# A change to a kernel

A Trainium2 kernel in raw Bass. Each change is traced through the code before it is run; then its result is given, and at the end why.

## The inputs

From the reference program:

~~~python
D_MODEL = 1024
BATCH = 1
SEQ = 256
DEPTH = 2
GRID_W = 64
CTX_LEN = 256
N_EVEN = (DEPTH + 1) // 2
N_ODD = DEPTH // 2
EPS = 1e-6
ROPE_HEAD_DIM = 64
ROPE_FREQS = ROPE_HEAD_DIM // 4
ROPE_BASE = 10000.0
SC_WIDTH = D_MODEL // 2
DA_HEADS = 4
DA_HEAD_DIM = ROPE_HEAD_DIM
DA_V_DIM = 2 * DA_HEAD_DIM
DA_QK_WIDTH = DA_HEADS * 2 * DA_HEAD_DIM
DA_WIDTH = DA_HEADS * DA_V_DIM
Q_BLOCK = 128
EVEN_SPLITS = (SC_WIDTH, 2 * SC_WIDTH, 3 * SC_WIDTH, 3 * SC_WIDTH + DA_QK_WIDTH, 3 * SC_WIDTH + 2 * DA_QK_WIDTH)
EVEN_IN = 3 * SC_WIDTH + 2 * DA_QK_WIDTH + DA_WIDTH
EVEN_OUT = SC_WIDTH + DA_WIDTH
POOL_WINDOWS = (2, 4, 8, 16)
POOL_RADII = tuple(w // 2 for w in POOL_WINDOWS)
POOL_GROUPS = 4
POOL_WIDTH = D_MODEL // 2
POOL_GROUP_DIM = POOL_WIDTH // POOL_GROUPS
RET_HEADS = 4
RET_QK_DIM = ROPE_HEAD_DIM
RET_V_DIM = 2 * RET_QK_DIM
RET_QK_WIDTH = RET_HEADS * RET_QK_DIM
RET_WIDTH = RET_HEADS * RET_V_DIM
RET_CHUNK = 128
ODD_OUT = POOL_WIDTH + RET_WIDTH
CHUNK = 64
def setup_inputs(seed=0):
    out = dict(first_inputs(seed))
    for name, value in second_inputs(seed + 1).items():
        if name != "x":
            out[name + "_2"] = value
    return out
def setup_inputs(seed=0):
    import zlib
    import numpy as np
    out = dict(_drawn_inputs(seed))
    spreads = {}
    factors = {'da_q_norm': 8.0,
     'da_k_norm': 8.0,
     'da_lq1': 8.0,
     'da_lk1': 8.0,
     'da_lq2': 8.0,
     'da_lk2': 8.0,
     'da_subln_g': 5.304,
     'pool_scale': 5.709,
     'ret_gn_g': 8.0,
     'ffn_conv_b': 8.0,
     'gdn_norm_w_2': 8.0,
     'hgrn_lb_logits_2': 8.0,
     'hgrn_norm_w_2': 8.0,
     'gla_w_gk2_2': 3.185,
     'gla_b_gk_2': 8.0,
     'gla_norm_w_2': 22.282}
    for name, (base, spread) in spreads.items():
        noise = np.random.default_rng([zlib.crc32(name.encode()), seed]).standard_normal(out[name].shape)
        drawn = base * np.exp(spread * noise) if base else spread * noise
        out[name] = __import__('jax').numpy.asarray(drawn.astype(out[name].dtype))
    for name, factor in factors.items():
        out[name] = (out[name] * factor).astype(out[name].dtype)
    return out
~~~

## The kernel

This version passes the check below. Parts that the changes do not touch are left out, as marked.

~~~python
import math
from contextlib import ExitStack, contextmanager
import numpy as np
import concourse.bass as bass
from concourse import mybir
from concourse.alu_op_type import AluOpType as ALU
F32 = mybir.dt.float32
F32R = mybir.dt.float32r
U32 = mybir.dt.uint32
ACT = mybir.ActivationFunctionType
AX_X = mybir.AxisListType.X
P = 128
D = 1024
KC = D // P
# ... lines 15 to 22 left out
SLOTS = 4
AHEAD = SLOTS - 1
# ... lines 25 to 29 left out
HIDDEN_ORDER = list(range(3)) + [j for beside in HIDDEN_BESIDE for j in beside]
BANKS = 4
LEVELS = 7
SUB = 16
# ... lines 34 to 54 left out
def vector_columns():
    at, n = {}, 0
# ... lines 57 to 61 left out
    ):
        at[name] = n
        n += width
    return at, n
FIRST_CONSTS = ("ident", "halves", "swap", "rope_cos", "rope_sin", "tri")
LATER_CONSTS = ("pool_w", "w_ba", "level_mask", "w_gk", "w_gk2")
class Signal:
    def __init__(self, sem, ahead=0):
        self.sem, self.ahead, self.tally = sem, ahead, {}
    def _of(self, who):
        return self.tally.setdefault(who, [0, 0, None, 0])
    def _value(self, who):
        base, local, reg, per = self._of(who)
        return base + local if reg is None else reg * per + (base + local)
    def inc(self, by=1):
        self._of("sent")[1] += by
        return self.sem, by
    def sent(self):
        return self.sem, self._value("sent") + self.ahead
    def due(self, who, n=1):
        self._of(who)[1] += n
        return self.sem, self._value(who) + self.ahead
    def free(self, who, n=1):
        self._of(who)[1] += n
        return self.sem, self._value(who)
    def seen(self, who, back=0):
        return self.sem, self._value(who) + self.ahead - back
# ... lines 89 to 99 left out
def build(nc, a, out, stop=None):
    with ExitStack() as ctx:
# ... lines 102 to 106 left out
        def signal(name, ahead=0):
            s = Signal(ctx.enter_context(nc.semaphore(name)), ahead)
            signals.append(s)
            return s
        raw = sb("raw", [P, SLOTS, KC, P])
# ... lines 112 to 119 left out
        R = sb("R", [P, 8, 512])
        W = sb("W", [P, 8, 512])
        VC, NV = vector_columns()
# ... lines 123 to 179 left out
        hi_ready = signal("hi_ready")
        lo_ready = signal("lo_ready")
        gemm_out = signal("gemm_out")
# ... lines 183 to 289 left out
            return vec[:, VC[name] + i:VC[name] + i + n]
        plan = [("ev_in", 24, "split"), ("ev_out", 8, "split"), ("up0", 44, "split"),
                ("down0", WIDE + KC, "split"), ("od_in", 16, "split"), ("od_out", 8, "split"), ("up1", 44, "split"), ("down1", 24, "split")]
        for i, (mixer, n) in enumerate((("gdn0", 32), ("hgrn", 32), ("gla", 24), ("gdn1", 32))):
            plan += [(f"{mixer}_in", n, "split"), (f"{mixer}_out", 8, "split"), (f"up_2_{i}", 44, "split"), (f"down_2_{i}", 24, "split")]
        if stop:
            plan = plan[:[p[0] for p in plan].index(stop) + 1]
        runs, kinds = [], []
        for name, n, kind in plan:
            if kind == "split":
                if not kinds or kinds[-1] == "raw":
                    runs.append(0)
                runs[-1] += n
            kinds += [kind] * n
        first_of = {name: sum(p[1] for p in plan[:j]) for j, (name, _, _) in enumerate(plan)}
        LATE_IN = ("hgrn_in", "gla_in", "gdn1_in")
        FIRST_LATE = [first_of[name] for name in (*(f"up_2_{i}" for i in range(4)), *LATE_IN) if name in first_of]
# ... lines 307 to 313 stand in the diff
        OUT_ASIDE = {4: SLOTS + 3, 5: SLOTS + 4, 6: SLOTS, 7: SLOTS + 1}
        aside_of.update({first_of[f"{mixer}_out"] + t: w for mixer in ("od", "gdn0", "hgrn", "gla", "gdn1") if f"{mixer}_out" in first_of for t, w in OUT_ASIDE.items()})
        FIRST_ASIDE = SLOTS + 5
        aside_of.update({first_of[name] + u: FIRST_ASIDE + u for name in ("up0", "od_in") if name in first_of for u in range(AHEAD)})
        def like(z, of):
            return z.rearrange("p (r b) n -> p r b n", b=of.shape[2])
        def weights_at(w, part):
            if w < SLOTS:
                return (w_hi, w_lo)[part][:, w]
            if w < SLOTS + 2:
                return Rr[:, 2 * (w - SLOTS) + part]
            if w >= FIRST_ASIDE:
                r = 4 * (w - FIRST_ASIDE) + 2 * part + 2
                return Fs[:, r:r + 2, :].rearrange("p r (b n) -> p r b n", b=4)
            r = 8 * (w - SLOTS - 3) + 4 * part
            return Xs[:, r:r + 4, T:2 * T].rearrange("p r (b n) -> p r b n", b=2)
# ... lines 330 to 333 left out
        def _(sp):
            def mod_pair(g):
                sp.dma_start(mod_places[g], a["mod"].rearrange("(a m) p n -> m p a n", a=2)[g]).then_inc(*mod_first[g].inc(16))
            sp.dma_start(vec[:, :], a["vec"]).then_inc(*vec_in.inc(16))
            mod_pair(0)
            mod_pair(1)
            for g in range(2, KC):
                if g < 6:
                    rows = slice(2 * (g - 2), 2 * (g - 1))
                    sp.dma_start(X[:, rows, :], a["x"][:, rows, :]).then_inc(*x_in[g - 2].inc(16))
                mod_pair(g)
            start = 0
            for name, first, n, kind in [(name, *run, kind) for name, n, kind in plan for run in ORDER.get(name, ((0, n),))]:
                down = name.startswith("down")
                src = a[name]
                def load(chunk, part, slot, after):
                    if after is not None:
                        sp.wait_ge(after[0].sem, after[1])
                    blocks = PARTS[part] if down else KC
                    of = src[chunk] if isinstance(chunk, int) else src[bass.ds(chunk, 1)].rearrange("a p n -> p (a n)")
                    sp.dma_start(raw[:, slot, 0:blocks, :].rearrange("p k n -> p (k n)"),
                                 of[:, part * KC * P:(part * KC + blocks) * P]).then_inc(loaded[slot].sem, 16)
                def used(g):
                    if g < 0:
                        return None
                    return (gemm_out, g + 1) if kinds[g] == "raw" else (lo_ready, kinds[:g + 1].count("split"))
                if name == "down0":
                    for t in range(n):
                        by, count = used(start + t - SLOTS)
                        sp.wait_ge(by.sem, count)
                        if t < WIDE:
                            to, of = raw[:, t % SLOTS], src[:, :, t * P:(t + 1) * P].rearrange("m p n -> p m n")
                        else:
                            to = raw[:, t % SLOTS, 0:FC - WIDE, :].rearrange("p k n -> p (k n)")
                            of = src[t - WIDE, :, WIDE * P:FC * P]
                        sp.dma_start(to, of).then_inc(loaded[t % SLOTS].sem, 16)
                    start += n
                    continue
                if name in ("ev_in", "gdn0_in"):
                    for t in range(n):
                        load(even_chunk(t) if name == "ev_in" else gdn_chunk(t), 0, t % SLOTS, used(start + t - SLOTS))
                    start += n
                    continue
# ... lines 377 to 387 stand in the diff
                            for u in range(per):
                                by, count = used(start + per + u)
                                load(i * per + (first + 2 * per + u), 0, u, (by, i * per + count))
                    start += n
                    continue
                peel = 0 if start >= SLOTS and kinds[start - 1] == kinds[start] else per
                for t in range(peel):
                    load(t // 3 if down else first + t, t % 3 if down else 0, t % SLOTS, used(start + t - SLOTS))
                with sp.Fori(0, (n - peel) // per) as i:
                    for u in range(per):
                        g, t = start + peel + u - SLOTS, peel + u
                        by, count = used(g)
                        load(i * 4 + t // 3 if down else i * per + (first + t), t % 3 if down else 0, u % SLOTS, (by, i * per + count))
                start += n
            if stop is None:
                for rows in (slice(0, 2), slice(2, 4), slice(4, 6), slice(6, 7), slice(7, 8)):
                    sp.wait_ge(*final_made.due("sp", rows.stop - rows.start))
                    sp.dma_start(out[:, rows, :], X[:, rows, 0:T]).then_inc(*stored.inc(16))
                sp.wait_ge(*stored.sent())
# ... lines 407 to 435 left out
        def _(pool):
# ... lines 437 to 444 left out
            for i, s in enumerate(s for s in signals if s.ahead):
                nc.gpsimd.memset(credit[:, i:i + 1], 0.0).then_inc(s.sem, s.ahead)
            def load(t, u):
                pool.dma_start(mod_ring[u], (a["mod_later"][t] if isinstance(t, int) else a["mod_later"][bass.ds(t, 1)].rearrange("a p n -> p (a n)"))).then_inc(mod_loaded[u].sem, 16)
            pool.wait_ge(*mod_turned.due("pool", 4))
            pool.dma_start(M[:, :, :], a["c_rows"]).then_inc(*c_rows_in.inc(16))
            for u in range(4):
                load(u, u)
            for t in range(4, SHARED + 4):
                pool.wait_ge(*mod_used.due("pool"))
                load(t, t % 4)
            with repeat(pool, (MOD_LATER - SHARED - 4) // 4, (mod_used, "pool", 4)) as i:
                for u in range(4):
                    pool.wait_ge(*mod_used.due("pool"))
                    load(i * 4 + (u + SHARED + 4), u)
            pool.wait_ge(*mod_used.due("pool", 4))
            pool.dma_start(R[:, 0:6, :], a["tables"]).then_inc(*later_consts.inc(16))
            pool.dma_start(M[:, :, :], a["pool_mat"]).then_inc(*later_consts.inc(16))
            for n in LATER_CONSTS:
                pool.dma_start(to[n][:], a[n]).then_inc(*later_consts.inc(16))
            if "hgrn_in" in [p[0] for p in plan]:
                pool_levels(pool)
        class Ahead:
            def __init__(self, n):
                self.n, self.runs, self.left, self.at = n, list(runs), 0, 0
# ... lines 470 to 479 stand in the diff
                    slot = slot, aside_of.get(self.at + self.n, slot)
                self.at += 1
                self.left -= 1
                return slot
            def skip(self, n):
                self.at += n
                self.left -= n
        ahead = {"act": Ahead(SLOTS), "dve": Ahead(AHEAD)}
        def split_hi(act, slot, fresh=False):
            if slot is None:
                return
            slot, to = slot if isinstance(slot, tuple) else (slot, slot)
            act.wait_ge(*loaded[slot].due("act", 16))
            if not fresh and to < SLOTS:
                act.wait_ge(*gemm_out.seen("act"))
            hi = weights_at(to, 0)
            nc.scalar.activation(hi, raw[:, slot, 0:hi.shape[1]] if len(hi.shape) == 3 else like(raw[:, slot], hi), ACT.Identity).then_inc(*hi_ready.inc())
        def split_lo(dve, slot):
            if slot is None:
                return
            slot, to = slot if isinstance(slot, tuple) else (slot, slot)
            dve.wait_ge(*hi_ready.due("dve"))
            hi, lo = weights_at(to, 0), weights_at(to, 1)
            nc.vector.tensor_tensor(lo, raw[:, slot, 0:hi.shape[1]] if len(hi.shape) == 3 else like(raw[:, slot], hi), hi, ALU.subtract).then_inc(*lo_ready.inc())
        act_counts = ((hi_ready, "sent", BANKS), *((loaded[s], "act", 16) for s in range(SLOTS)), (gemm_out, "act", BANKS),
                      (gemm_taken, "act", BANKS))
        dve_counts = ((lo_ready, "sent", BANKS), (hi_ready, "dve", BANKS), (gemm_out, "dve", BANKS), (gemm_taken, "dve", BANKS))
        def act_tile(act, tiles=1, wait=False):
            for _ in range(tiles):
                here = gemm_out.due("act")
                if wait:
                    act.wait_ge(*here)
                split_hi(act, ahead["act"].next())
        def dve_tile(dve, tiles=1):
            for _ in range(tiles):
# ... lines 515 to 520 stand in the diff
            with repeat(dve, tiles // SLOTS - late, *dve_counts):
                dve_tile(dve, SLOTS)
                gemm_out.due("dve", SLOTS)
                gemm_taken.due("dve", SLOTS)
            ahead["dve"].skip(tiles - SLOTS * (1 + late))
        def pe_block(to, w_slot, k, x_hi, x_lo, start, stop):
            nc.tensor.matmul(to, weight_block(w_slot, 0, k), x_hi, start=start, stop=False)
            nc.tensor.matmul(to, weight_block(w_slot, 0, k), x_lo, start=False, stop=False)
            return nc.tensor.matmul(to, weight_block(w_slot, 1, k), x_hi, start=False, stop=stop)
        def rows_of(k, n):
            return Xs[:, k, 0:n], Xs[:, KC + k, 0:n]
        def pe_group(pe, first, n, ready, order=tuple(range(KC)), rows=rows_of):
            for u in range(first, first + AHEAD):
                pe.wait_ge(*lo_ready.due("pe"))
                pe.wait_ge(*gemm_taken.free("pe"))
            for k in order:
                ready(k)
                for u in range(first, first + AHEAD):
                    last = pe_block(gb[:, u % BANKS, 0:n], u % SLOTS, k, *rows(k, n), k == order[0], k == order[-1])
                    if k == order[-1]:
                        last.then_inc(*gemm_out.inc())
        SEQ = (slice(0, T), slice(T, 2 * T))
        MIX_EARLY = (4, 5)
        BY_SEQ = range(4, KC)
        EV_BESIDE = {4: 0, 5: 2, 6: 4, 7: KC}
# ... lines 546 to 551 left out
        def pe_seq_group(pe, tiles, s, stats_at=None, last=()):
            for k in range(KC):
                pe.wait_ge(*h_ready.due("pe"))
                for u in tiles:
                    done = pe_block(gb[:, u, SEQ[s]], FIRST_ASIDE + u if u < AHEAD else u, k, Xs[:, k, SEQ[s]], Xs[:, KC + k, SEQ[s]], k == 0, k == KC - 1)
# ... lines 557 to 560 left out
        def pe_features(pe, tiles, n, ready=None, by_seq=False, gain=False):
            def tile(u):
                pe.wait_ge(*lo_ready.due("pe"))
# ... lines 564 to 567 left out
            peel = SLOTS if ready or by_seq or tiles == SLOTS else 0
# ... lines 569 to 573 left out
            if by_seq:
                for u in range(AHEAD):
                    pe.wait_ge(*lo_ready.due("pe"))
                    pe.wait_ge(*gemm_taken.free("pe"))
                pe_seq_group(pe, range(AHEAD), 0, stats_at=1)
                pe_seq_group(pe, range(AHEAD), 1, last=range(AHEAD))
            for u in range(SLOTS if gain else AHEAD if ready or by_seq else 0, peel):
                tile(u)
            if tiles > peel:
                with repeat(pe, (tiles - peel) // SLOTS, (gemm_out, "sent", SLOTS), (gemm_taken, "pe", SLOTS), (lo_ready, "pe", SLOTS)):
                    for u in range(SLOTS):
                        tile(u)
        def pe_tokens(pe, tiles, n, halfway=None):
            with repeat(pe, tiles // SLOTS, (gemm_out, "sent", SLOTS), (gemm_taken, "pe", SLOTS), (lo_ready, "pe", SLOTS)):
                for u in range(0, SLOTS, 2):
                    if u and halfway:
                        halfway()
                    pe.wait_ge(*lo_ready.due("pe", 2))
# ... lines 592 to 607 left out
        def pe_stats(pe, n, layer_norm):
# ... lines 609 to 612 left out
            if layer_norm:
                pe.wait_ge(*gemm_taken.seen("pe"))
# ... lines 615 to 617 left out
        def pe_warm(pe, n):
            for _ in range(n):
                nc.tensor.matmul(mb[:, 0, :], ones[:, :], vec[:, 0:512], start=True, stop=True)
        def pe_out(pe, n, ready, layer_norm=False, warm=5, order=tuple(range(KC)), rows=rows_of, aside={}):
            pe_group(pe, 0, n, ready, order, rows)
            for m in range(AHEAD, KC):
                pe.wait_ge(*lo_ready.due("pe"))
# ... lines 625 to 630 left out
        def pe_out_by_seq(pe, ready, order):
            pe_group(pe, 0, 2 * T, ready, order, lambda k, n: mix_split(k))
            for m in range(AHEAD, KC):
                pe.wait_ge(*lo_ready.due("pe"))
# ... lines 635 to 646 left out
        def pe_ffn(pe, n, stats, layer_norm=False, warm=5, aside={}, gain=False, late=None):
            pe_features(pe, 2 * FC, n, pe_h(pe), gain=gain and "up")
            for m in range(KC):
                pe.wait_ge(*gemm_taken.free("pe"))
                for part, blocks in enumerate(PARTS):
                    slot = aside.get(3 * m + part, (3 * m + part) % SLOTS)
                    pe.wait_ge(*lo_ready.due("pe"))
                    for b in range(blocks):
                        k = KC * part + b
                        if m == 0:
                            pe.wait_ge(*gemm_taken.seen("pe", 2 * FC + 1 - 2 * (k + 1)))
                        last = pe_block(gb[:, m % BANKS, 0:n], slot, b, hid[:, 0, k, :], hid[:, 1, k, :], k == 0, k == FC - 1)
                    last.then_inc(*gemm_out.inc())
            if late is not None:
                pe_gain_sums(pe, late)
# ... lines 662 to 669 left out
        def pe_ffn0(pe):
            pe_features(pe, 2 * FC, 2 * T, by_seq=True)
            for k in range(WIDE):
                pe.wait_ge(*lo_ready.due("pe"))
                at = HIDDEN_ORDER.index(k)
                pe.wait_ge(*hidden_ready.due("pe", at - HIDDEN_ORDER.index(k - 1) if k else 1))
                for m in range(KC):
                    if k == 0 and m in (4, 6):
                        pe.wait_ge(*gemm_taken.seen("pe", 6 - m))
# ... lines 679 to 681 left out
            for m in range(KC):
                pe.wait_ge(*lo_ready.due("pe"))
# ... lines 684 to 691 left out
            pe.wait_ge(*gemm_taken.seen("pe", 5))
# ... lines 693 to 699 left out
        def act_hidden(act, k, back):
            act.wait_ge(*gemm_taken.seen("act", back))
# ... lines 702 to 705 left out
        def act_down0(act):
            act.wait_ge(*gemm_out.seen("act"))
# ... lines 708 to 713 left out
            dve_hidden(dve, EARLY)
            for k in range(WIDE):
                dve_tile(dve)
                for j in HIDDEN_BESIDE[k]:
                    dve_hidden(dve, j)
                dve_mod_tile(dve, MOD_LATER + MOD_TILES - WIDE + k, k % 4)
            gemm_out.due("dve", WIDE)
        table = {"now": None}
        def use_table(name):
            if table["now"] != name:
                nc.scalar.preload_act_table_set(name)
                table["now"] = name
        LN_EXP, SILU = "natural_log_exp_and_others", "silu_and_others"
        def act_squares(act, n, tiles, beside=None, late=None):
            use_table(LN_EXP)
            for m in range(KC):
# ... lines 730 to 736 stand in the diff
                    act_tile(act, tiles - 1 if last else tiles)
                act.wait_ge(*gemm_taken.due("act"))
                if m > 2:
                    act.wait_ge(*sq_added.due("act"))
                nc.scalar.activation(squares_at(m, n) if m else sq_sum(n), X[:, m, 0:n], ACT.Square, scale=1 / 32).then_inc(*sq_ready.inc())
                if late is not None:
                    act_gained(act, "ffn", late, m)
                if beside:
                    beside(m)
                if last and tiles == 1:
                    act_tile(act, 1)
            sq_added.due("act")
        def act_out(act, mixer=None):
            use_table(LN_EXP)
            for _ in range(3):
                split_hi(act, ahead["act"].next())
            for m in range(KC):
# ... lines 754 to 758 left out
                if mixer is not None:
                    act_gained(act, "mix", mixer, m)
                for _ in range(1 if 2 <= m < KC - 1 else 0):
                    split_hi(act, ahead["act"].next())
            sq_added.due("act")
        def act_seq_norm(act, layer, norm, beside_row, between=None):
# ... lines 765 to 792 left out
            act.wait_ge(*gemm_out.seen("act"))
# ... lines 794 to 855 left out
        def dve_seq_norm(dve, part, layer, norm, mods_done, beside_row, beside=None, banks=None):
# ... lines 857 to 882 left out
            if banks:
                dve.wait_ge(*gemm_out.seen("dve"))
# ... lines 885 to 932 left out
                    scaled(k + 2, 1)
                low(k, 1)
        GN = T + 2
        def act_gained(act, which, i, m):
            if which == "ffn":
                nc.scalar.activation(M[:, m, :], X[:, m, 0:T], ACT.Identity, scale=ln_gain(which, i, m)[0]).then_inc(*gain_rows.inc())
                return
            if m == 0:
                at = VC[f"{which}_g"]
                both = vec[:, at:at + VC[f"{which}_b"] - at + 32].rearrange("p (a c) -> p c a", a=2)
                nc.scalar.activation(Pj[:, 0:KC, T:GN], both[:, KC * i:KC * i + KC, :], ACT.Identity)
            nc.scalar.activation(Pj[:, m, 0:T], X[:, m, 0:T], ACT.Identity, scale=ln_gain(which, i, m)[0]).then_inc(*gain_rows.inc())
        def pe_gain_sums(pe, i):
            pe.wait_ge(*first_loaded.due("pe", 16))
            at = VC["ffn_g"] + KC * i
            step = VC["ffn_b"] - VC["ffn_g"]
# ... lines 949 to 954 stand in the diff
                last = nc.tensor.matmul(mb[:, 0, 0:T], first_in[:, k // 4, k % 4, :], M[:, k, :], start=k == 0, stop=k == KC - 1)
            last.then_inc(*gemm_out.inc())
        def pe_gained(pe):
            pe.wait_ge(*first_loaded.due("pe", 16))
            gemm_taken.free("pe")
            for k in range(KC):
                pe.wait_ge(*gain_rows.due("pe"))
                last = nc.tensor.matmul(mb[:, 0, 0:GN], first_raw[:, k // 4, k % 4, :], Pj[:, k, 0:GN], start=k == 0, stop=k == KC - 1)
            last.then_inc(*gemm_out.inc())
        late_row = W[:, 7, 0:T]
        def dve_late_norm(dve, whole=False):
            acc, mean, to = mb[:, 0, :], W[:, 2, T:2 * T], late_row if whole else W[:, 6, 0:T]
            dve.wait_ge(*gemm_out.due("dve"))
            nc.vector.tensor_scalar(small[:, 158:159], acc[:, T:T + 1], -1.0, None, ALU.mult).then_inc(*dve_step.inc())
            nc.vector.tensor_copy(small[:, 159:160], acc[:, T + 1:T + 2])
            dve.wait_ge(*dve_step.sent())
# ... lines 971 to 1037 left out
        def dve_sums(dve, m, n, layer_norm):
# ... lines 1039 to 1041 left out
            dve.wait_ge(*gemm_taken.seen("dve"))
# ... lines 1043 to 1048 left out
            dve.wait_ge(*sq_ready.seen("dve"))
# ... lines 1050 to 1055 left out
        def dve_out(dve, layer=None, mixer=None):
            dve_tile(dve, 4)
            for m in range(KC):
                dve.wait_ge(*gemm_out.due("dve"))
                gemm_taken.due("dve")
                if layer is None:
# ... lines 1062 to 1066 left out
                dve_sums(dve, m, T, layer is None)
                if 3 <= m < KC - 1:
                    dve_tile(dve)
            if mixer is not None:
                nc.vector.memset(small[:, 158:159], 0.0).then_inc(*gemm_taken.inc())
                dve_tile(dve)
        def dve_residual(dve, layer, part, n, tiles, beside=None, stats=0, banks=None, late=False):
            for m in range(KC):
                held = stats and m == KC - 1
                dve_tile(dve, (tiles if held else tiles - 1) if tiles > 1 else 0 if held else 1)
                if beside:
                    beside(m)
                dve.wait_ge(*gemm_out.due("dve", tiles))
                gemm_taken.due("dve")
                if layer is None:
# ... lines 1082 to 1093 left out
                if stats:
                    dve_sums(dve, m, stats, layer is None)
                if tiles > 1 and not held or tiles == 1 and held:
                    dve_tile(dve)
                if late and held:
                    nc.vector.memset(small[:, 158:159], 0.0).then_inc(*gemm_taken.inc())
                    dve_tile(dve)
        def dve_down1(dve):
            for m in range(KC):
# ... lines 1103 to 1108 left out
                if last:
                    dve.wait_ge(*gemm_taken.seen("dve"))
# ... lines 1111 to 1122 left out
        def dve_ffn(dve, layer, n, split=True, mods=None, gain=False):
            conv = layer is not None
            def pair(i):
                for u in range(2):
                    peeled = gain and isinstance(i, int)
                    late = peeled and u == 0
                    j = i * 2 + (u if isinstance(i, int) else u + 2 * gain)
                    ab, bb = gb[:, 2 * u, 0:n], gb[:, 2 * u + 1, 0:n]
                    if late:
# ... lines 1132 to 1135 left out
                    if conv:
                        dve.wait_ge(*here)
                        at = lambda c: vec[:, bass.ds(i * 2 + (u + c), 1)] if not isinstance(i, int) else vec[:, j + c:j + c + 1]
                        tap = [at(VC["ffn_conv"] + 66 * layer + 22 * t) for t in range(3)]
                        t = W[:, 6 + u, 0:n]
                        t3, a3 = (z.rearrange("p (s t) -> p s t", t=T) for z in (t, ab))
                        link(dve, nc.vector.tensor_scalar(t, ab, tap[1], at(VC["ffn_conv_b"] + 22 * layer), ALU.mult, ALU.add))
# ... lines 1143 to 1146 left out
                    if not peeled or late:
# ... lines 1148 to 1151 left out
                    g = W[:, 6 if late else 4 + u, 0:n]
                    jj = slice(j, j + 1) if isinstance(i, int) else bass.ds(j, 1)
                    if split:
                        link(dve, nc.vector.tensor_tensor(g, g, bb, ALU.mult))
                        link(dve, nc.vector.tensor_copy(hid[:, 0, jj, :], g))
                        nc.vector.tensor_tensor(hid[:, 1, jj, :], g, hid[:, 0, jj, :], ALU.subtract).then_inc(*gemm_taken.inc(1 if late else 2))
                    else:
                        nc.vector.tensor_tensor(Pj[:, jj, 0:n], g, bb, ALU.mult).then_inc(*gemm_taken.inc(2))
                    if mods is not None and not isinstance(i, int):
                        for v in (2 * u, 2 * u + 1):
                            dve_mod_tile(dve, i * 4 + (MOD_TILES + mods + v), v)
            steps = 2 * ((2 if conv else 0) + (2 if split else 0) + (4 if mods is not None else 0))
# ... lines 1164 to 1166 left out
            with repeat(dve, FC // 2 - last - gain, *dve_counts, (gemm_taken, "sent", 4), (silu_done, "dve", 2),
                        *(((dve_step, "sent", steps),) if steps else ()), *(((conv_done, "sent", 2),) if conv else ()),
                        *(((mod_used, "sent", 4), *((mod_loaded[u], "dve", 16) for u in range(4))) if mods is not None else ())) as i:
                pair(i)
            ahead["dve"].skip(4 * (FC // 2 - last - 1 - gain))
# ... lines 1172 to 1175 left out
        def act_ffn(act, layer, n, split=True, gain=False):
            conv = layer is not None
            use_table(SILU)
            def pair(first=False):
                for u in range(2):
                    if first and u == 0:
                        gemm_out.due("act", 2)
                        split_hi(act, ahead["act"].next())
# ... lines 1184 to 1187 left out
                    act_tile(act, 1, wait=not conv)
                    if conv:
                        act.wait_ge(*conv_done.due("act"))
                    src = W[:, 6 + u, 0:n] if conv else gb[:, 2 * u, 0:n]
                    nc.scalar.activation(W[:, 4 + u, 0:n], src, ACT.Silu).then_inc(*silu_done.inc())
                    act_tile(act, 1)
                    gemm_taken.due("act", 2)
            last = 0 if split else 1
            if gain:
                pair(first=True)
            with repeat(act, FC // 2 - last - gain, *act_counts, (silu_done, "sent", 2), *(((conv_done, "act", 2),) if conv else ())):
                pair()
            ahead["act"].skip(4 * (FC // 2 - last - 1 - gain))
            if last:
                for k in range(EARLY):
                    act_hidden(act, k, BANKS)
                pair()
# ... lines 1205 to 1210 stand in the diff
                use_table(SILU)
            if late:
                act_late(act)
                nc.scalar.activation(to(0), src(late_row), func)
                for u in range(1, BANKS):
                    act_tile(act, 1, wait=True)
                    gemm_taken.due("act")
                    nc.scalar.activation(to(u), src(gb[:, u, :]), func).then_inc(*gemm_taken.inc())
            with repeat(act, chunks // BANKS - late, *act_counts, (gemm_taken, "sent", BANKS)) as i:
                for u in range(BANKS):
                    act_tile(act, 1, wait=True)
                    gemm_taken.due("act")
                    nc.scalar.activation(to(i * BANKS + (u + BANKS * late)), src(gb[:, u, :]), func).then_inc(*gemm_taken.inc())
            ahead["act"].skip(chunks - BANKS * (1 + late))
        def act_keep_tokens(act, tiles, n, to):
            per = n // P // 2
            with repeat(act, tiles // BANKS, *act_counts, (gemm_taken, "sent", BANKS)) as i:
# ... lines 1228 to 1233 left out
            ahead["act"].skip(tiles - BANKS)
# ... lines 1235 to 1250 left out
        def gn_roots(act, items, out=0, parts=1, banks=score_banks, floor=eps[:, 0:1], square=None):
# ... lines 1252 to 1256 left out
            def hi(i):
                src, _, gate = items[i]
                y = src if gate is None else gate
# ... lines 1260 to 1276 left out
        def gn_dve_out(dve, items, parts=1, out=0):
            n = 2 * T // parts
            def gated(i):
                dve.wait_ge(*gn_sq.due("dve"))
                src, gains, gate = items[i]
                if gate is None:
                    nc.vector.tensor_scalar(src, src, gains[0], None, ALU.mult).then_inc(*dve_step.inc())
                    return
                for q in range(len(gains)):
                    at = slice(q, q + 1) if len(gains) > 1 else slice(0, 2)
                    nc.vector.scalar_tensor_tensor(out=gate[:, at], in0=src[:, at], scalar=gains[q], in1=gate[:, at],
                                                   op0=ALU.mult, op1=ALU.mult).then_inc(*dve_step.inc())
            def apply(i):
# ... lines 1290 to 1293 left out
                if gate is None:
# ... lines 1295 to 1299 left out
            def lo(i):
                src, _, gate = items[i]
                y = src if gate is None else gate
# ... lines 1303 to 1328 left out
        MOD_TURNS = (range(0, 4), range(4, 6), range(6, 7), range(7, 8))
# ... lines 1330 to 1341 left out
        def pe_first(pe):
            pe.wait_ge(*vec_in.due("pe", 16))
            for _ in range(7):
                nc.tensor.matmul(mb[:, 2, 0:P], ones[:, :], vec[:, 0:P], start=True, stop=True)
            pe.wait_ge(*silu_c_ready.due("pe"))
            for g in range(KC):
                pe.wait_ge(*mod_first[g].due("pe", 16))
                if g > 1:
                    pe.wait_ge(mod_kept.sem, g - 1)
# ... lines 1351 to 1371 left out
        def act_first(act):
# ... lines 1373 to 1403 left out
            ahead["act"].begin()
# ... lines 1405 to 1419 left out
        def dve_first(dve):
# ... lines 1421 to 1436 left out
            ahead["dve"].begin()
# ... lines 1438 to 1460 left out
        def dve_mod(dve, b):
            dve.wait_ge(*mod_turned.due("dve"))
            at = slice(MOD_TURNS[b].start, MOD_TURNS[b].stop)
            n = len(MOD_TURNS[b])
            to = modv[:, 0, 0:MOD_TILES, :].rearrange("p (a m) s -> p m a s", a=2)[:, at]
            bias = vcol("mod_b", 0, MOD_TILES).rearrange("p (a m) -> p m a", a=2)[:, at].unsqueeze(3).broadcast_to([P, n, 2, 2])
            link(dve, nc.vector.tensor_tensor(to, turned_mods(b).rearrange("p (m a s) -> p m a s", m=n, a=2), bias, ALU.add))
            gain = vcol("norm1_g", at.start, n).unsqueeze(2).broadcast_to([P, n, 2])
            nc.vector.scalar_tensor_tensor(out=modA[:, 0, 0, at], in0=modv[:, 0, KC + at.start:KC + at.stop, :], scalar=1.0, in1=gain,
                                           op0=ALU.add, op1=ALU.mult).then_inc(*mod_ready.inc())
        mod_all = modv[:, :, :, :].rearrange("p l c s -> p (l c) s")
        def dve_mod_tile(dve, at, u):
            dve.wait_ge(*mod_loaded[u].due("dve", 16))
            here = slice(at, at + 1) if isinstance(at, int) else bass.ds(at, 1)
# ... lines 1475 to 1484 left out
        def dve_mods(dve, n):
            for _ in range(n):
# ... lines 1487 to 1509 left out
        def pe_even(pe):
# ... lines 1511 to 1521 left out
            for n in range(4, 8):
                pe.wait_ge(*lo_ready.due("pe"))
# ... lines 1524 to 1526 left out
            for u in (0, 2):
                pe.wait_ge(*lo_ready.due("pe", 2))
# ... lines 1529 to 1555 left out
            def mix(u):
                h, b = UNITS[u]
                if b == 0 and h:
                    pe.wait_ge(*gn_sq.seen("pe", -h))
# ... lines 1560 to 1565 left out
            def unit(s):
# ... lines 1567 to 1570 left out
                if s == 0:
                    pe.wait_ge(*roped.seen("pe"))
                    pe.wait_ge(*gemm_taken.seen("pe", 1))
# ... lines 1574 to 1579 left out
            for n in range(12, 24):
                pe.wait_ge(*lo_ready.due("pe"))
                gemm_taken.free("pe")
                pe.wait_ge(*gemm_taken.seen("pe", 3 if n == 12 else 2))
# ... lines 1584 to 1587 left out
            pe.wait_ge(*gemm_taken.seen("pe"))
            pe_out_by_seq(pe, lambda k: pe.wait_ge(*mix_ready.due("pe")), (4, 5, 6, 7, 0, 1, 2, 3))
        def act_even(act):
# ... lines 1591 to 1594 left out
            def keep(n, bank):
# ... lines 1596 to 1598 left out
                split_hi(act, ahead["act"].next())
            def keep_tokens(u):
# ... lines 1601 to 1605 left out
                for _ in range(2):
                    split_hi(act, ahead["act"].next())
# ... lines 1608 to 1800 left out
        def pe_odd(pe):
            def tile(u, n):
                pe.wait_ge(*lo_ready.due("pe"))
# ... lines 1804 to 1807 left out
            def pair(u, n, between):
                pe.wait_ge(*lo_ready.due("pe", 2))
# ... lines 1810 to 1823 left out
            def swaps(i, back):
                for i in (i, i + 1):
                    pe.wait_ge(*gemm_taken.seen("pe", back))
                    pe.wait_ge(*roped.free("pe"))
                    nc.tensor.matmul(free_banks[i % 2][:, 0:T], swap[:, :], Pj[:, i, 0:T], start=True, stop=True).then_inc(*turned.inc())
            def score_two(g):
                if g == 0:
                    pe.wait_ge(*roped.seen("pe"))
# ... lines 1832 to 1839 left out
            def pool_tokens():
                pe.wait_ge(*later_consts.due("pe", 16 * (2 + len(LATER_CONSTS))))
                pe.wait_ge(*gemm_taken.seen("pe", 2))
# ... lines 1843 to 1854 left out
            def value(h):
                if h % 2 == 0:
                    pe.wait_ge(*gemm_taken.seen("pe", 2 if h == 0 else 0))
# ... lines 1858 to 1866 left out
            for u in range(AHEAD):
                pe.wait_ge(*lo_ready.due("pe"))
                pe.wait_ge(*gemm_taken.free("pe"))
            pe_seq_group(pe, range(AHEAD), 0, stats_at=1, last=range(2))
            pe.wait_ge(*lo_ready.due("pe"))
# ... lines 1872 to 1895 left out
        def act_odd_keep(act, t, to, func=ACT.Identity):
# ... lines 1897 to 1902 left out
        def act_odd(act):
# ... lines 1904 to 1962 left out
            for _ in range(2):
                split_hi(act, ahead["act"].next())
# ... lines 1965 to 1970 left out
        def dve_odd(dve):
            def lo_next(tiles=1):
                dve_tile(dve, tiles)
                gemm_out.due("dve", tiles)
                gemm_taken.due("dve", tiles)
# ... lines 1976 to 2036 left out
        inst = lambda flat, at, n=2: flat[:, at:at + n * 1024].rearrange("p (h a t) -> p h a t", h=HG, a=n)
# ... lines 2038 to 2055 left out
        late = [sbank[:, :], mb[:, 1, :], mb[:, 2, :], mb[:, 0, :]]
# ... lines 2057 to 2060 left out
        s16 = lambda at: small[:, at:at + 16].rearrange("p (a h) -> p a h", a=2)
# ... lines 2062 to 2071 left out
        def pe_gdn(pe, i, ready):
            chunk = lambda t: slice(t * P, (t + 1) * P)
            block_of = lambda bank, hh, t: bank[:, (2 * hh + t) * P:(2 * hh + t + 1) * P]
            def tile(n, between=None):
                pe.wait_ge(*lo_ready.due("pe"))
# ... lines 2077 to 2122 left out
            def gather():
# ... lines 2124 to 2126 left out
                for r in range(1, SUB):
                    at = T + r * SUB - (8 if r >= 8 else 0)
                    last = nc.tensor.matmul(sbank[:, at:at + SUB], sub_runs[:, r, :], pick_row[:, :], start=True, stop=True)
                last.then_inc(*subs_out.inc())
            def turn_rows(g):
                pe.wait_ge(*(rows_dve if g else spread_dve).due("pe"))
                for r in range(4):
                    last = nc.tensor.transpose(late[g][:, r * P:(r + 1) * P],
                                               sub_rows_T[:, :, :, 4 * g + r].rearrange("p b c -> p (b c)"), ident[:, :])
                last.then_inc(*rows_out.inc())
            def turn_cols(g):
# ... lines 2138 to 2140 left out
                for c in range(4):
                    last = nc.tensor.transpose(late[g][:, c * P:(c + 1) * P],
# ... lines 2143 to 2162 left out
            for n in range(AHEAD, len(GDN_TILES)):
                if n >= AHEAD + i:
                    tile(n)
                if n == 3:
                    if i:
                        pe.wait_ge(*mean_kept.due("pe", 2 * len(LATE_IN)))
# ... lines 2169 to 2222 left out
            pe.wait_ge(*gemm_taken.seen("pe", 2))
# ... lines 2224 to 2236 left out
            for n, (l, g) in enumerate(steps):
                pe.wait_ge(*inv_y_kept.due("pe"))
                if n == 0:
                    pe.wait_ge(*gemm_taken.seen("pe"))
                if n >= 2:
                    pe.wait_ge(inv_done.sem, inv_base["pe"] + n - 1)
# ... lines 2243 to 2311 left out
        def act_gdn(act, i):
# ... lines 2313 to 2317 left out
            def square(h):
                act.wait_ge(*conv_kept.seen("act_kept"))
# ... lines 2320 to 2358 left out
            def keep_cols(g):
                act.wait_ge(*rows_out.due("act", 17 if g == 0 else 1))
                nc.scalar.activation(X[:, :, T:2 * T].rearrange("p h (m c) -> p h m c", c=SUB)[:, :, :, 4 * g:4 * g + 4],
                                     late[g].rearrange("p (c h m) -> p h m c", c=4, h=HG), ACT.Identity).then_inc(*rows_act.inc())
# ... lines 2363 to 2372 left out
            for n, (kind, h) in enumerate(GDN_TILES):
# ... lines 2374 to 2386 left out
                else:
# ... lines 2388 to 2396 left out
                    if OUT_LATE <= n < 31:
                        split_hi(act, ahead["act"].next())
# ... lines 2399 to 2430 left out
            for n in range(4 * (LEVELS - FIRST_LEVEL)):
# ... lines 2432 to 2440 left out
                if n == 10:
                    split_hi(act, ahead["act"].next())
# ... lines 2443 to 2460 left out
        def dve_gdn(dve, i):
# ... lines 2462 to 2544 left out
                link(dve, nc.vector.tensor_tensor(cube, sub_inv[:, 0:8, 0:8].unsqueeze(2).broadcast_to([P, 8, 8, 8]),
                                                  cross_low.unsqueeze(1).broadcast_to([P, 8, 8, 8]), ALU.mult))
                link(dve, nc.vector.reduce_sum(half, cube, AX_X))
                link(dve, nc.vector.tensor_tensor(cube, half.unsqueeze(2).broadcast_to([P, 8, 8, 8]),
                                                  sub_inv[:, 8:16, 8:16].rearrange("p j r -> p r j").unsqueeze(1).broadcast_to([P, 8, 8, 8]), ALU.mult))
                nc.vector.reduce_sum(sub_inv[:, 0:8, 8:16], cube, AX_X).then_inc(*solved.inc())
            def spread_rows():
                dve.wait_ge(*solved.sent())
                flat = Pflat[:, 10240:10496]
                nc.vector.tensor_tensor(sub_rows_T.rearrange("p b c i -> p b (c i)"), flat.unsqueeze(1).broadcast_to([P, NSUB, SUB * SUB]),
                                        pick_sub[:, :].unsqueeze(2).broadcast_to([P, NSUB, SUB * SUB]), ALU.mult).then_inc(*spread_dve.inc())
            def keep_rows(g):
                dve.wait_ge(*rows_out.due("dve"))
                nc.vector.tensor_copy(sub_rows[:, :, 4 * g:4 * g + 4], late[g].rearrange("p (i m) -> p m i", i=4)).then_inc(*rows_dve.inc())
            def decayed_queries():
                dve.wait_ge(*conv_kept.due("dve", 16))
                nc.vector.tensor_tensor(q_dec, q_dec, P2[:, 0:HG, P:T], ALU.mult).then_inc(*q_decayed.inc())
# ... lines 2562 to 2567 stand in the diff
                    gemm_out.due("dve")
                gemm_taken.due("dve")
                if kind != "z":
                    conv(n)
                if n == 4:
                    softplus_arg()
                    nc.vector.memset(sub_inv, 0.0).then_inc(*dve_step.inc())
                    dve.wait_ge(*dve_step.sent())
                    nc.vector.tensor_copy(Pflat[:, 10240:10496:SUB + 1], ones[:, 0:SUB]).then_inc(*dve_step.inc())
                if n == 9:
                    log_decays()
                if n == 10:
                    differences(0)
                    differences(1)
                if n == 11:
                    differences(2)
                if n == 12:
# ... lines 2585 to 2623 left out
            for l in range(FIRST_LEVEL, LEVELS):
                for g in range(4):
                    if l > FIRST_LEVEL:
                        dve.wait_ge(inv_done.sem, inv_base_dve[0] + 4 * (l - 1 - FIRST_LEVEL) + g + 1)
# ... lines 2628 to 2646 left out
        class Gla:
            def __init__(self, name, heads):
# ... lines 2649 to 2651 left out
                at = 2 * n
                self.v = Pflat[:, at:at + 2048].rearrange("p (t n) -> p t n", t=TC)
# ... lines 2654 to 2663 left out
            def log_gate(self, half, h, t):
                at = t * self.heads * P + h * P
                return Xs[:, 8 * half + at // T, T + at % T:T + at % T + P]
# ... lines 2667 to 2685 left out
        def pe_gla_core(pe, z):
# ... lines 2687 to 2730 left out
            early = KC // 2 if len(z.units) > 4 else 0
            def value(c):
# ... lines 2733 to 2737 left out
                if early and c == early:
                    last.then_inc(*head_out.inc(early // 2))
                elif c % 2 and c >= early:
                    last.then_inc(*head_out.inc())
            def first_exponents():
                pe.wait_ge(*gate_lo.due("pe"))
                pe.wait_ge(*level_ready.seen("pe") if z.name == "gla" else level_ready.due("pe"))
# ... lines 2745 to 2749 left out
            pe.wait_ge(*gemm_taken.seen("pe"))
            exponents(1)
            for u in range(len(z.units)):
                if u < 2:
                    pe.wait_ge(*mixed.due("pe") if u < z.heads // 4 else mixed.seen("pe"))
                else:
                    banks_free(u - 2)
                if u == len(z.units) - 1:
                    pe.wait_ge(*spans_exp.due("pe", 2))
                    for c in range(early):
# ... lines 2760 to 2765 left out
            for c in range(early, KC):
                value(c)
                if c % 2 and c > 1:
                    gn_sums(pe, range(0 if c == early + 1 else c // 2 - 1, c // 2), z.parts)
# ... lines 2770 to 2861 left out
        def act_last_tokens(act, to, first_exps):
            for u in range(BANKS):
# ... lines 2864 to 2866 left out
                if u == 1:
                    split_hi(act, ahead["act"].next())
                    first_exps()
                    split_hi(act, ahead["act"].next())
            for _ in range(2):
                split_hi(act, ahead["act"].next())
# ... lines 2873 to 2925 left out
        def dve_hgrn(dve):
            z = hgrn_
            dve_late_norm(dve, whole=True)
            dve_pass(dve, KC, late=True)
            dve.wait_ge(*gemm_taken.seen("dve"))
# ... lines 2931 to 2971 left out
        def act_gla(act):
            z = gla_
            act_keep(act, 8, lambda i: P2[:, bass.ds(i, 1), :], lambda s: s[:, 0:T], late=True)
# ... lines 2975 to 2986 left out
        def dve_gla(dve):
# ... lines 2988 to 2990 left out
            dve_pass(dve, 16, late=True)
# ... lines 2992 to 3004 left out
        def _(pe):
# ... lines 3006 to 3015 left out
            for i, mixer in second:
                if f"{mixer}_in" in names:
                    {"hgrn": pe_hgrn, "gla": pe_gla}.get(mixer, lambda e, r: pe_gdn(e, i // 3, r))(pe, pe_h(pe))
                if f"up_2_{i}" in names:
                    pe_ffn(pe, T, T, layer_norm=True, warm=0, aside=DOWN_ASIDE, gain=True, late=i if i < 3 else None)
        @block.scalar
        def _(act):
# ... lines 3023 to 3037 left out
            for i, mixer in second:
# ... lines 3039 to 3042 left out
                if f"up_2_{i}" in names:
                    act_ffn(act, None, T, gain=True)
                    act_squares(act, T, 3, beside=(lambda m: act_bounds(act, m)) if i == 0 else None, late=i if i < 3 else None)
                    act_ln(act, "ffn", i, i < 3)
        @block.vector
        def _(dve):
# ... lines 3049 to 3070 left out
            for i, mixer in second:
# ... lines 3072 to 3077 left out
                if f"up_2_{i}" in names:
                    dve_ffn(dve, None, T, gain=True)
                    dve_residual(dve, None, 0, T, 3, stats=T, beside=(lambda m: dve_bounds(dve, m)) if i == 0 else None, late=i < 3)
# ... lines 3081 to 3119 left out
def lay_out(v):
# ... lines 3121 to 3169 left out
    at, n = vector_columns()
    r["vec"] = f(np.concatenate([vec[k] for k in at], 1).astype(np.float32, copy=False))
# ... lines 3172 to 3185 left out
~~~

## The check

Each version is built for the chip and then run in the instruction-level simulator with its race detector on. The run must end, and the outputs must be finite and agree with the reference within bounds. A version can fail by a data race, a semaphore race, a deadlock, NaN or inf, wrong values, a read of memory that it has not written, or a refusal by the build. The simulator fills memory that was never written with NaN and refuses most reads of bytes that still belong to an earlier tile.

## Change 1, to the kernel above

~~~diff
--- before.py
+++ after.py
@@ -307,7 +307,7 @@
         first_raw, first_in = (Pj[:, r:r + 2, :].rearrange("p r (b n) -> p r b n", b=4) for r in (20, 22))
         for g in FIRST_LATE:
             kinds[g] = "late"
-        kinds_in = {g: g in [first_of[name] for name in LATE_IN if name in first_of] for g in FIRST_LATE}
+        late_in = {g: g in [first_of[name] for name in LATE_IN if name in first_of] for g in FIRST_LATE}
         aside_of = {}
         DOWN_ASIDE = {22: SLOTS, 23: SLOTS + 1}
         aside_of.update({first_of[f"down_2_{i}"] + t: w for i in range(4) if f"down_2_{i}" in first_of for t, w in DOWN_ASIDE.items()})
@@ -377,11 +377,12 @@
                 per = 12 if down else SLOTS
                 if start in FIRST_LATE:
                     chunk_of = gdn_chunk if name == "gdn1_in" else lambda t: first + t
-                    for t in (1, 2, 0, 3, *range(4, n if name == "gdn1_in" else 8)):
+                    early = name in LATE_IN
+                    for t in ((0, 4, 1, 2, 3) if early else (1, 2, 0, 3, 4)) + tuple(range(5, n if name == "gdn1_in" else 8)):
                         if t:
-                            load(chunk_of(t), 0, t % SLOTS, used(start + t - SLOTS))
+                            load(chunk_of(t), 0, t % SLOTS, used(start + t - SLOTS + (early and (-SLOTS if t == 4 else t in (5, 6, 7)))))
                         else:
-                            sp.wait_ge(gemm_out.sem, start - KC + AHEAD)
+                            sp.wait_ge(gemm_out.sem, start - KC + (0 if early else AHEAD))
                             sp.dma_start((first_in if name in LATE_IN else first_raw).rearrange("p r b n -> p (r b n)"), src[chunk_of(0)]).then_inc(*first_loaded.inc(16))
                     if name != "gdn1_in" and n > 2 * per:
                         with sp.Fori(0, (n - 2 * per) // per) as i:
@@ -470,10 +471,7 @@
             def begin(self):
                 self.left, self.at = self.runs.pop(0), 0
             def next(self):
-                if self.at + self.n in FIRST_LATE:
-                    if self.n == SLOTS and kinds_in[self.at + self.n]:
-                        self.skip(1)
-                        return None
+                if self.at + self.n in FIRST_LATE and not late_in[self.at + self.n]:
                     self.skip(1)
                 slot = (self.at + self.n) % SLOTS if self.left > self.n else None
                 if slot is not None:
@@ -515,6 +513,7 @@
                 split_lo(dve, ahead["dve"].next())
         def dve_pass(dve, tiles, late=False):
             if late:
+                ahead["dve"].skip(1)
                 dve_tile(dve, SLOTS - 2)
                 gemm_out.due("dve", SLOTS - 1)
                 gemm_taken.due("dve", SLOTS)
@@ -730,7 +729,7 @@
                 last = m == KC - 1
                 if last and tiles > 1:
                     act_tile(act)
-                    for _ in range(2 if late is None else 3):
+                    for _ in range(2):
                         split_hi(act, ahead["act"].next())
                     gemm_out.due("act", 2)
                 else:
@@ -949,6 +948,7 @@
             for k in range(KC):
                 nc.tensor.matmul(mb[:, 0, T:GN], first_in[:, k // 4, k % 4, :], vec[:, at + k:at + k + step + 1:step], start=k == 0, stop=k == KC - 1)
         def pe_gained_in(pe):
+            pe.wait_ge(*lo_ready.seen("pe", -SLOTS))
             gemm_taken.free("pe")
             for k in range(KC):
                 pe.wait_ge(*gain_rows.due("pe"))
@@ -1205,6 +1205,7 @@
         def act_late(act):
             gemm_out.due("act")
             gemm_taken.due("act")
+            ahead["act"].skip(1)
             act.wait_ge(*late_normed.due("act"))
         def act_keep(act, chunks, to, src, func=ACT.Identity, late=False):
             if func == ACT.Silu:
@@ -2562,6 +2563,7 @@
             for n, (kind, h) in enumerate(GDN_TILES):
                 if i and n == 0:
                     dve_late_norm(dve, whole=True)
+                    ahead["dve"].skip(1)
                 else:
                     if n <= OUT_LATE and not (i and n == 1):
                         dve_tile(dve)
~~~

### Trace

1. The hunks in order.
   - `kinds_in` becomes `late_in`, with the same contents.
   - The SP loader for `LATE_IN` loads in order 0, 4, 1, 2, 3, 5, 6, 7. It changes the `used` counts for t = 4..7 and the `gemm_out` threshold for tile 0. It touches `raw` slots, `first_in` (`Pj` rows 22 and 23), `loaded` and `first_loaded`.
   - `Ahead.next` no longer skips or returns None at a `LATE_IN` start.
   - `dve_pass` with `late` gains `skip(1)`.
   - `act_squares` makes two extra `split_hi` calls in the last trip, down from three with `late`.
   - `pe_gained_in` gains a wait on `lo_ready`.
   - `act_late` gains `skip(1)`.
   - `dve_gdn` gains `skip(1)` at `i and n == 0`.

2. `late_in` is read only in `next`, under `self.at + self.n in FIRST_LATE and not late_in[...]`. The key exists for every member of `FIRST_LATE`. For `up_2_i` the value is False, so `skip(1)` runs as before. No reader of `kinds_in` remains in the printed lines. This closes.

3. The positions, counting from the down phase as 0, with its 24 tiles and the mixer's tile 0 at position 24. Slot 0 at position 24 would be tile 0's, but tile 0 goes to `first_in`, and SP now puts tile 4 in `raw` slot 0 first (4 % 4 = 0). So position 24 stands for tile 4, and position 28 must be skipped once by each engine.
   - ACT (n = 4): trips m = 0..6 split three each, positions 4..24. Trip 7 splits 25, then 26 and 27. `at` ends at 24, and `act_late` makes it 25, so the next position is 29.
   - Old ACT: None at 24, then 25, 26, 27, 28, ending at 25. The count of three falls to two because position 24 is now real.
   - DVE (n = 3): trip m splits 3+3m, 4+3m and 5+3m. Trip 7 is held and splits 24, 25, 26, and after the memset 27. `at` ends at 25, and a skip makes it 26, so the next position is 29.
   - Old DVE skipped at 24 and did 25, 26, 27, 28, ending at 26.
   Both engines agree on 24, 25, 26, 27, 29, and `hi_ready` and `lo_ready` keep their totals.

4. Is the skip reached once on each path? DVE: `dve_hgrn` and `dve_gla` call `dve_pass(..., late=True)`, where the skip precedes the first `dve_tile`; `dve_gdn` skips at n = 0, makes no tile at n = 1, and takes position 29 at n = 2. ACT: `act_keep(..., late=True)` calls `act_late` before `act_tile`. The line by which `act_gdn` meets the late tile is left out. The final `skip(chunks - BANKS * (1 + late))` sees the same `at` as before.

5. The loader's counts. Let c0 be the split count up to `start - 1`; `kinds[start]` is "late", so it does not count. The new lo order gives tile 4 → c0+1, tile 1 → c0+2, tile 2 → c0+3, tile 3 → c0+4, tile 5 → c0+5.
   - t = 4: `used(start - 4)` is c0-3, the lo of down tile 20, the last user of raw slot 0.
   - t = 1, 2, 3: `used(start-3)`.. are c0-2, c0-1, c0, the lo of down tiles 21, 22, 23.
   - t = 5: `used(start+2)` is c0+2, tile 1's lo. t = 6: c0+3, tile 2's. t = 7: `used(start+4)` is c0+4, tile 3's.
   - t = 8: `used(start+4)` is c0+4, above the c0+1 that slot 0 needs. t = 9: c0+5, tile 5's lo.
   The loop for `hgrn_in` and `gla_in` starts at t = 8 with the same values, and its middle trips add `i * per`. For `up_2_i`, `early` is False and adds 0, and its order is 1, 2, 0, 3, 4, 5, 6, 7 as before. No raw slot is overwritten before its lo is taken.

6. Does each `loaded[slot]` still match the split order? Slot 0 receives tile 20, tile 4, tile 8; ACT waits in that order, 16 at a time. Each load is issued after the former occupant's lo, so two loads of one slot are never both in flight. The Trainium skill's DMA page warns against two in-flight transfers sharing one semaphore; that does not arise here.

7. Weights. Tile 4's hi overwrites `w_hi` slot 0 at ACT's third split of trip 6. `act_tile` has by then taken 21 `gemm_out`, and `split_hi` waits on `gemm_out.seen("act")`, so down tile 20, the last reader of slot 0, is done. Tile 1 goes to slot 1 after 22, covering tile 21. Tiles 2 and 3 use slots 2 and 3, last read by tiles 18 and 19, because `DOWN_ASIDE` moves 22 and 23 away. The lo write follows through `hi_ready`. The increment rides on the matmul itself, which the Trainium skill's PSUM page gives as a completion signal.

8. PE reads weights by slot, but lo completions now come as 4, 1, 2, 3. Could a wait for c0+1 let tile 1's matmul read an unready slot 1? That is the danger, and `pe.wait_ge(*lo_ready.seen("pe", -SLOTS))` addresses it: back = -4 adds 4. With PE's tally at c0 after 24 down tiles, it waits for c0+4, all of tiles 4, 1, 2, 3. Later waits of c0+1..c0+4 for tiles 1..4 are then already met, and tile 5 waits for c0+5, its own.
   The tally must be c0 at that point, so `pe_gained_in` must precede the waits of tiles 1..3. Its call is left out. It reads only `first_in` and `M`, whose rows are made from `X` before the norm, and `dve_late_norm` comes before the first split inside the mixer; those lines fit a call before the tiles.

9. Can the new PE wait close a cycle? The c0+4 lo is DVE's last `dve_tile` in trip 7. It needs hi of position 27, made by ACT in trip 7 before that trip's `gemm_taken` wait. That needs tile 3 loaded, needing lo of down tile 23, which is DVE's trip 6. DVE trip 7 needs 24 down outputs and printed waits on ACT. None needs `pe_gained_in`'s output.
   ACT's wait for tile 4 in trip 6 needs lo of tile 20, which is DVE's trip 5, after the square of m = 5 that ACT has already issued. No cycle appears.

10. Tile 0's DMA now waits for `gemm_out` ≥ `start - 8` instead of `start - 5`: 16 of the 24 down outputs. It stands ahead of the other loads on SP, but all down loads are already issued, and outputs 1..16 (through m = 5, part 0) need no mixer tile, so it is reached. For `gla_in` and `gdn1_in`, the overwritten `first_in` was last read under that name by an earlier mixer's late tile. The printed `act_gained` writes for "ffn" go to `M`, and "mix" uses `Pj` rows 0..7. The down matmuls use `hid`; if that shared these bytes, the old threshold would have been violated too by m = 7, which reads every block. Any other users of those rows during the down phase are in lines left out. `first_loaded` is waited by PE before each next use.

11. The riskiest new access is PE's read of slots 1..3 after the lo order changed; `lo_ready.seen("pe", -SLOTS)` closes it, given the call order that step 8 infers. The counters of ACT, DVE and SP all re-align at position 29. What remains open is the left-out call sites of `act_late` and `pe_gained_in`, and left-out users of `Pj` rows 22 and 23. The forecast is a pass.

Verdict before the run: it passes the check (chance of passing: 86 in 100).

### Result

The version passed the check.

## Why change 1 passed

A near version failed with a data race:

~~~text
RaceCondition: Single-core race (core 0)
READ(raw) without proper synchronization with prior op WRITE(raw) that updates loaded0 to 1216, but this READ only waited on loaded0 >= 1200. The prior op is SDMA packets on HWDGE queue of SP (qSPDynamicHW) engines 0,1,2,3,4,5,6,7,8,9,10,11,12,13,14,15 (#321 on engine 0).
Prior Instruction I-839 :  SP DMACopy out=[dt.float32@raw_set:[[4096, 128], [1, 1024]], R64[SP_bcreg0_lo:SP_bcreg0_hi]] in=[dt.float32@in_hgrn_in_set:R[SP_tmp_837][[1024, 128], [1, 1024]], R64[SP_bcreg0_lo:SP_bcreg0_hi]] queue=qSPDynamicHW mode=Copy oob_is_err=True cce_op=AluOpType.bypass single_packet=False ant_dge_precooked=True  update:S[loaded0]+=16
[cut]
~~~

From that version to this one:

~~~diff
--- before.py
+++ after.py
@@ -514,4 +514,5 @@
         def dve_pass(dve, tiles, late=False):
             if late:
+                ahead["dve"].skip(1)
                 dve_tile(dve, SLOTS - 2)
                 gemm_out.due("dve", SLOTS - 1)
@@ -521,5 +522,5 @@
                 gemm_out.due("dve", SLOTS)
                 gemm_taken.due("dve", SLOTS)
-            ahead["dve"].skip(tiles - SLOTS * (1 + late) + late)
+            ahead["dve"].skip(tiles - SLOTS * (1 + late))
         def pe_block(to, w_slot, k, x_hi, x_lo, start, stop):
             nc.tensor.matmul(to, weight_block(w_slot, 0, k), x_hi, start=start, stop=False)
~~~

The rule that decides the case comes from the code. ACT waits on `loaded[slot]` and signals `hi_ready`, DVE waits only on `hi_ready`, so both must take the same slots in the same order.

Tile 4 now fills raw slot 0 early, and both engines split positions 24 to 27. Each must then drop position 28 before its next split. ACT does this in `act_late`, which leaves `at` at 25 with n = 4. DVE does it with the `ahead["dve"].skip(1)` placed first in `dve_pass`, which leaves `at` at 26 with n = 3. Both next take 29, slot 1.

The near version put that skip at the end, as `+ late`, so the total was the same. DVE's first late tile was then position 28, slot 0, while the `hi_ready` it waited on was for slot 1. It therefore read raw slot 0 with nothing ordering it after the latest load there. The message says the read waited only on loaded0 >= 1200 while an `in_hgrn_in` load, with a register source as in the `Fori`, raises loaded0 to 1216. The reader is not named; it is likely DVE's subtract against tile 8's load, with 1200 likely tile 4's.

On a chip. No chip run of this version is shown, and a pass in the simulator leaves that open.

The trace in hindsight. The forecast was right. Step 3 decided it: ACT and DVE both run 24, 25, 26, 27, 29, and step 4 saw that "the skip precedes the first `dve_tile`", which is what the near version lacked. Recounted: the lo counts c0-3 for tile 4's load and c0+2 to c0+4 for tiles 5 to 7 hold, as do 16 outputs reaching m = 5, part 0.

Step 8's place for `pe_gained_in`, step 4's ACT path in `act_gdn` and step 10's other users of `Pj` rows 22 and 23 rested on left-out lines. The pass settles these doubts for the simulator only.

To carry over. When a change moves a skip in a slot counter that two engines keep separately, compare the position each takes at its very next step, because an equal total after the pass does not keep them on the same slot in between.
